# Attention-branch RMS scale moved to ScalarE square root and VectorE reciprocal, with a larger work-tile ring and nearby output-projection steps reordered

A Trainium2 kernel in Tile, reviewed for correctness before it was run.

## The reference

~~~python
import math
import jax, jax.numpy as jnp
from jax import lax
import numpy as np
D_MODEL = 1024
BATCH = 1
SEQ = 512
DEPTH = 1
D_RNN = D_MODEL // 2
N_RNN_BLOCKS = 8
RNN_BLOCK = D_RNN // N_RNN_BLOCKS
CONV_WIDTH = 4
CONV_LEFT = 2
LRU_C = 8.0
N_ATTN_HEADS = 8
HEAD_DIM = 64
D_ATTN = N_ATTN_HEADS * HEAD_DIM
DILATED_PATTERNS = ((128, 1), (512, 4), (2048, 16))
Q_BLOCK = 128
N_BUCKETS = 32
MAX_DISTANCE = 1024
D_MIX = D_RNN + D_ATTN
D_IN = 2 * D_RNN + 3 * D_ATTN
D_FF = 4 * D_MODEL
EPS = 1e-6
NEG_INF = -1e30
kernel_name = "hybrid_rglru_dilated_attn_block"
def rms_norm(x, g):
    xf = x.astype(jnp.float32)
    y = xf * lax.rsqrt(jnp.mean(xf * xf, axis=-1, keepdims=True) + EPS)
    return (y * g.astype(jnp.float32)).astype(x.dtype)
def t5_bucket(rel):
    nb = N_BUCKETS // 2
    max_exact = nb // 2
    ret = jnp.where(rel > 0, nb, 0)
    n = jnp.abs(rel)
    nf = jnp.maximum(n, 1).astype(jnp.float32)
    large = max_exact + (jnp.log(nf / max_exact) / math.log(MAX_DISTANCE / max_exact)
                         * (nb - max_exact)).astype(jnp.int32)
    large = jnp.minimum(large, nb - 1)
    return ret + jnp.where(n < max_exact, n, large)
def centred_depthwise_conv(x, w, b):
    S = x.shape[1]
    xp = jnp.pad(x, ((0, 0), (CONV_LEFT, CONV_WIDTH - 1 - CONV_LEFT), (0, 0)))
    y = b
    for k in range(CONV_WIDTH):
        y = y + xp[:, k:k + S] * w[k]
    return y
def rg_lru(x, wa, ba, wx, bx, lam, reverse):
    B, S, _ = x.shape
    xb = x.reshape(B, S, N_RNN_BLOCKS, RNN_BLOCK)
    r = jax.nn.sigmoid((jnp.einsum('bsnc,ncd->bsnd', xb, wa).reshape(B, S, D_RNN) + ba).astype(jnp.float32))
    i = jax.nn.sigmoid((jnp.einsum('bsnc,ncd->bsnd', xb, wx).reshape(B, S, D_RNN) + bx).astype(jnp.float32))
    log_a = -LRU_C * jax.nn.softplus(-lam.astype(jnp.float32)) * r
    a = jnp.exp(log_a)
    b_in = jnp.sqrt(-jnp.expm1(2.0 * log_a)) * (i * x.astype(jnp.float32))
    def combine(c1, c2):
        a1, b1 = c1
        a2, b2 = c2
        return a1 * a2, a2 * b1 + b2
    _, h = lax.associative_scan(combine, (a, b_in), reverse=reverse, axis=1)
    return h
def dilated_attention(q, k, v, rel_bias):
    B, S, H, Dh = q.shape
    nb = S // Q_BLOCK
    scale = Dh ** -0.5
    pats = []
    for window, dil in DILATED_PATTERNS:
        half = window // (2 * dil)
        offs = jnp.arange(-half, half + 1, dtype=jnp.int32) * dil
        bias = rel_bias[t5_bucket(offs)].astype(jnp.float32).T
        pats.append((offs, bias))
    q_blocks = q.reshape(B, nb, Q_BLOCK, H, Dh).transpose(1, 0, 2, 3, 4)
    def one_block(args):
        qb, n = args
        pos = n * Q_BLOCK + jnp.arange(Q_BLOCK, dtype=jnp.int32)
        outs, lses = [], []
        for offs, bias in pats:
            kpos = pos[:, None] + offs[None, :]
            valid = (kpos >= 0) & (kpos < S)
            kidx = jnp.clip(kpos, 0, S - 1)
            kg = k[:, kidx]
            vg = v[:, kidx]
            logits = jnp.einsum('bqhd,bqjhd->bhqj', qb, kg).astype(jnp.float32) * scale
            logits = logits + bias[None, :, None, :]
            logits = jnp.where(valid[None, None], logits, NEG_INF)
            lse = jax.nn.logsumexp(logits, axis=-1)
            p = jnp.exp(logits - lse[..., None])
            outs.append(jnp.einsum('bhqj,bqjhd->bqhd', p.astype(v.dtype), vg).astype(jnp.float32))
            lses.append(lse)
        w = jax.nn.softmax(jnp.stack(lses, axis=0), axis=0)
        w = jnp.transpose(w, (0, 1, 3, 2))[..., None]
        o = jnp.sum(w * jnp.stack(outs, axis=0), axis=0)
        return o.astype(q.dtype)
    out = lax.map(one_block, (q_blocks, jnp.arange(nb, dtype=jnp.int32)))
    return out.transpose(1, 0, 2, 3, 4).reshape(B, S, H * Dh)
def setup_inputs(seed: int = 0) -> dict:
    key = jax.random.key(seed)
    ks = jax.random.split(key, 24)
    f32 = jnp.float32
    def nrm(k, shape, s):
        return jax.random.normal(k, shape, f32) * s
    def gain(k, shape):
        return 1.0 + 0.02 * jax.random.normal(k, shape, f32)
    def lam(k):
        u = jax.random.uniform(k, (DEPTH, D_RNN), f32, minval=0.9, maxval=0.999)
        s = u ** (1.0 / LRU_C)
        return jnp.log(s) - jnp.log1p(-s)
    return {
        "x": jax.random.normal(ks[0], (BATCH, SEQ, D_MODEL), f32),
        "attn_norm_g": gain(ks[1], (DEPTH, D_MODEL)),
        "w_in": nrm(ks[2], (DEPTH, D_MODEL, D_IN), D_MODEL ** -0.5),
        "conv_w": nrm(ks[3], (DEPTH, CONV_WIDTH, D_RNN), CONV_WIDTH ** -0.5),
        "conv_b": nrm(ks[4], (DEPTH, D_RNN), 0.01),
        "lru_wa_fwd": nrm(ks[5], (DEPTH, N_RNN_BLOCKS, RNN_BLOCK, RNN_BLOCK), RNN_BLOCK ** -0.5),
        "lru_ba_fwd": nrm(ks[6], (DEPTH, D_RNN), 0.01),
        "lru_wx_fwd": nrm(ks[7], (DEPTH, N_RNN_BLOCKS, RNN_BLOCK, RNN_BLOCK), RNN_BLOCK ** -0.5),
        "lru_bx_fwd": nrm(ks[8], (DEPTH, D_RNN), 0.01),
        "lru_lam_fwd": lam(ks[9]),
        "lru_wa_bwd": nrm(ks[10], (DEPTH, N_RNN_BLOCKS, RNN_BLOCK, RNN_BLOCK), RNN_BLOCK ** -0.5),
        "lru_ba_bwd": nrm(ks[11], (DEPTH, D_RNN), 0.01),
        "lru_wx_bwd": nrm(ks[12], (DEPTH, N_RNN_BLOCKS, RNN_BLOCK, RNN_BLOCK), RNN_BLOCK ** -0.5),
        "lru_bx_bwd": nrm(ks[13], (DEPTH, D_RNN), 0.01),
        "lru_lam_bwd": lam(ks[14]),
        "rel_bias": nrm(ks[15], (N_BUCKETS, N_ATTN_HEADS), 0.5),
        "norm_rnn_g": gain(ks[16], (DEPTH, D_RNN)),
        "norm_attn_g": gain(ks[17], (DEPTH, D_ATTN)),
        "w_out": nrm(ks[18], (DEPTH, D_MIX, D_MODEL), D_MIX ** -0.5),
        "mlp_norm_g": gain(ks[19], (DEPTH, D_MODEL)),
        "w_up": nrm(ks[20], (DEPTH, D_MODEL, D_FF), D_MODEL ** -0.5),
        "w_down": nrm(ks[21], (DEPTH, D_FF, D_MODEL), D_FF ** -0.5),
        "final_norm_g": gain(ks[22], (D_MODEL,)),
    }
def reference(x, attn_norm_g, w_in, conv_w, conv_b,
              lru_wa_fwd, lru_ba_fwd, lru_wx_fwd, lru_bx_fwd, lru_lam_fwd,
              lru_wa_bwd, lru_ba_bwd, lru_wx_bwd, lru_bx_bwd, lru_lam_bwd,
              rel_bias, norm_rnn_g, norm_attn_g, w_out,
              mlp_norm_g, w_up, w_down, final_norm_g):
    B, S, _ = x.shape
    for l in range(DEPTH):
        h = rms_norm(x, attn_norm_g[l])
        proj = h @ w_in[l]
        xr, gate, q, k, v = jnp.split(
            proj, [D_RNN, 2 * D_RNN, 2 * D_RNN + D_ATTN, 2 * D_RNN + 2 * D_ATTN], axis=-1)
        xr = centred_depthwise_conv(xr, conv_w[l], conv_b[l])
        h_f = rg_lru(xr, lru_wa_fwd[l], lru_ba_fwd[l], lru_wx_fwd[l], lru_bx_fwd[l], lru_lam_fwd[l], False)
        h_b = rg_lru(xr, lru_wa_bwd[l], lru_ba_bwd[l], lru_wx_bwd[l], lru_bx_bwd[l], lru_lam_bwd[l], True)
        y_rnn = (h_f + h_b).astype(x.dtype) * jax.nn.gelu(gate)
        qh = q.reshape(B, S, N_ATTN_HEADS, HEAD_DIM)
        kh = k.reshape(B, S, N_ATTN_HEADS, HEAD_DIM)
        vh = v.reshape(B, S, N_ATTN_HEADS, HEAD_DIM)
        y_attn = dilated_attention(qh, kh, vh, rel_bias)
        mix = jnp.concatenate([rms_norm(y_rnn, norm_rnn_g[l]), rms_norm(y_attn, norm_attn_g[l])], axis=-1)
        x = x + mix @ w_out[l]
        h = rms_norm(x, mlp_norm_g[l])
        x = x + jnp.square(jax.nn.relu(h @ w_up[l])) @ w_down[l]
    return rms_norm(x, final_norm_g)
_drawn_inputs = setup_inputs
def setup_inputs(seed=0):
    import zlib
    import numpy as np
    out = dict(_drawn_inputs(seed))
    spreads = {}
    factors = {'lru_ba_fwd': 41.056,
     'lru_bx_fwd': 31.713,
     'lru_ba_bwd': 41.651,
     'lru_bx_bwd': 30.773,
     'norm_rnn_g': 74.933,
     'norm_attn_g': 79.315,
     'mlp_norm_g': 14.172,
     'final_norm_g': 22.615}
    for name, (base, spread) in spreads.items():
        noise = np.random.default_rng([zlib.crc32(name.encode()), seed]).standard_normal(out[name].shape)
        drawn = base * np.exp(spread * noise) if base else spread * noise
        out[name] = __import__('jax').numpy.asarray(drawn.astype(out[name].dtype))
    for name, factor in factors.items():
        out[name] = (out[name] * factor).astype(out[name].dtype)
    return out
~~~

## The kernel before

This version passed the check below.

Parts that the change does not touch are left out, as marked.

~~~python
import math
from collections import deque
from contextlib import ExitStack
import numpy as np
import concourse.bass as bass
import concourse.tile as tile
from concourse import mybir
from concourse._compat import with_exitstack
from concourse.masks import make_identity
FT = mybir.dt.float32
FR = mybir.dt.float32r
AF = mybir.ActivationFunctionType
OP = mybir.AluOpType
P = 128
S = 512
D = 1024
KD = D // P
NH = 8
DH = 64
NBUCK = 32
MAXD = 1024
PATTERNS = ((128, 1), (512, 4), (2048, 16))
EPS = 1e-6
LRU_C = 8.0
NEG = -1e30
DFF = 4096
NF = DFF // P
PRE = 6
SC = (20, 21, 22, 23, 24, 25, 26, 27, 40, 41, 43, 45, 47, 49, 51, 53)
HF = NF // 2
NQ = HF // 4
TH = S // 2
NL = 3
WN = 160
NBC = NH * 2 * S // P
NK = TH + WN
OC = (256, 640)
VEC = {}
# ... lines 39 to 44 left out
NVEC = _o
STEPS = (
    "n0 n1 n2 4:11 4:t1 n3 4:t2 4:21 4:22 4:t3 8:11 8:t1 4:t4 8:21 8:t2 8:22 8:t3 12:11 12:t1 8:t4 12:t2 12:22 12:t3 12:21 12:t4",
    "0:11 0:t1 0:21 0:t2 0:22 0:t3 8:11 8:t1 0:t4 8:21 8:t2 8:22 8:t3 12:11 12:t1 8:t4 12:21 12:t2 12:22 12:t3 4:11 4:t1 12:t4 4:t2 4:22 4:t3 4:21 4:t4")
QUADS = ((4, 8, 12), (0, 8, 12, 4))
ON_ACT = {(h, f, k) for h in range(2) for f in QUADS[h] if (h, f) != (0, 4) for k in ("21", "22", "t3", "t4")}
OSEQ = ("11", "s2", "s3", "s4", "21", "s1", "22")
def up_steps(h):
    return [("n", int(s[1:])) if s[0] == "n" else (s.split(":")[1], int(s.split(":")[0])) for s in STEPS[h].split()]
def up_quadrants(w, f):
    a = w[f:f + 4].reshape(2, 2, P, 2, S).transpose(3, 0, 2, 1, 4)
    w[f:f + 4] = a.reshape(4, P, 2 * S).copy()
def bias_layout(rel_bias):
    rel = np.arange(-(S - 1), S)
    m = np.zeros(rel.shape, np.int64)
    for window, dil in PATTERNS:
        half = window // (2 * dil)
        m += (rel % dil == 0) & (np.abs(rel) <= half * dil)
    nb = NBUCK // 2
    me = nb // 2
    n = np.abs(rel)
    nf = np.maximum(n, 1).astype(np.float32)
    large = me + (np.log(nf / np.float32(me)) / np.float32(math.log(MAXD / me))
                  * np.float32(nb - me)).astype(np.int32)
    large = np.minimum(large, nb - 1)
    bucket = np.where(rel > 0, nb, 0) + np.where(n < me, n, large)
    idx = (rel & 1) * S + (rel >> 1) + TH - 1
    keep = (m > 0) & (rel > 1 - S)
    pos = np.zeros((2 * S,), np.int64)
    pos[idx[keep]] = bucket[keep]
    logm = np.full((2 * S,), NEG, np.float32)
    logm[idx[keep]] = np.log(m[keep].astype(np.float64)).astype(np.float32)
    return np.concatenate([rel_bias[pos].T.reshape(P, NBC), np.tile(logm, NH).reshape(P, NBC)], axis=1)
@with_exitstack
def hybrid_kernel(ctx: ExitStack, tc, xw0, xw, xn, w_in, w_v, w_out, w_up, w_dn, gates, vecs, bias, fg, out):
    nc = tc.nc
    consts = ctx.enter_context(tc.tile_pool(name="consts", bufs=1))
    big = ctx.enter_context(tc.tile_pool(name="big", bufs=1))
    stream = ctx.enter_context(tc.tile_pool(name="stream", bufs=3))
    work = ctx.enter_context(tc.tile_pool(name="work", bufs=1))
    dram = ctx.enter_context(tc.tile_pool(name="dram", bufs=1, space=bass.MemoryType.DRAM))
    psum = ctx.enter_context(tc.tile_pool(name="psum", bufs=1, space=bass.MemoryType.PSUM))
    ctx.enter_context(tc.manual_schedule(engines={nc.tensor.engine, nc.scalar.engine, nc.vector.engine, nc.gpsimd.engine}))
    act = nc.scalar.activation
    stt = nc.vector.scalar_tensor_tensor
    NG = 42
    def g_(name, dt=FT, shape=(P, S)):
        return work.tile(list(shape), dt, name=name, tag="g", bufs=NG)
    def small(name, w):
        return work.tile([P, w], FT, name=name, tag="sm%d" % w, bufs=8)
    def ps_(name, tag):
        return psum.tile([P, S], FT, name=name, tag=tag, bufs={"pj": 4, "gs": 2, "et": 2}[tag])
    def f(t):
        return t.bitcast(FT)
    vt = consts.tile([P, NVEC], FT, name="vt")
    def vec(n, i):
        return vt[:, VEC[n] + i:VEC[n] + i + 1]
    epsb = consts.tile([P, 1], FT, name="epsb")
    nc.vector.memset(epsb, EPS)
    ident = consts.tile([P, P], FT, name="ident")
    make_identity(nc, ident)
    mhalf = consts.tile([P, 4], FT, name="mhalf")
    nc.gpsimd.memset(mhalf, -0.5)
    warm = consts.tile([P, 1], FT, name="warm")
    act(warm, epsb, AF.Exp)
    pwarm = ps_("pwarm", "et")
    one = nc.const_aps.tensor(1.0, [P, P], FT)
    for _ in range(8):
        nc.tensor.matmul(pwarm[:, :P], lhsT=one, rhs=one, start=True, stop=True)
    def softplus_consts():
        ts, tt = nc.gpsimd.tensor_scalar, nc.gpsimd.tensor_tensor
        lam = vt[:, VEC["lam"]:VEC["lam"] + 8]
        e8, sp, z, z2, pl = [small(n, 8) for n in ("e8", "sp8", "z8", "z28", "pl8")]
        cneg = consts.tile([P, 8], FT, name="cneg")
        chalf = consts.tile([P, 8], FT, name="chalf")
        stt(e8, lam, -1.0, lam, op0=OP.mult, op1=OP.max)
        nc.vector.tensor_scalar(sp, lam, -1.0, 0.0, op0=OP.mult, op1=OP.max)
        yield
        act(e8, e8, AF.Exp, scale=-1.0)
        yield
        nc.vector.tensor_scalar(z, e8, 2.0, None, op0=OP.add)
        nc.vector.reciprocal(z, z)
        tt(z, z, e8, op=OP.mult)
        tt(z2, z, z, op=OP.mult)
        ts(pl, z2, 1.0 / 19, 1.0 / 17, op0=OP.mult, op1=OP.add)
        for c in (15, 13, 11, 9, 7, 5, 3, 1):
            if c == 7:
                yield
            tt(pl, pl, z2, op=OP.mult)
            ts(pl, pl, 1.0 / c, None, op0=OP.add)
        tt(pl, pl, z, op=OP.mult)
        ts(pl, pl, 2.0, None, op0=OP.mult)
        tt(sp, pl, sp, op=OP.add)
        ts(cneg, sp, -LRU_C, None, op0=OP.mult)
        ts(chalf, sp, 0.5 * LRU_C, None, op0=OP.mult)
        yield cneg, chalf
    spc = softplus_consts()
    chunks = []
    chunks.extend([None] * 3)
    chunks.append(w_in[3])
    for ct in range(4, 8):
# ... lines 146 to 151 left out
    for n in range(2):
        for q in range(2):
            chunks.append(w_out[0, n, q])
    for n in OSEQ:
        chunks.append(("o", n))
    cu, cq, cd_ = {}, {}, []
    for h in range(2):
# ... lines 159 to 165 left out
        cd_.append(len(chunks))
        for a, b in (("11", "s1"), ("s2", "22"), ("s3", "21")):
            for q in range(NQ):
                chunks.extend([(h, a, q), (h, b, q)])
        chunks.extend([(h, "s4", q) for q in range(NQ)])
    C_G, C_V, C_QK, C_WO, C_WA, C_UP = 4, 8, 12, 20, 24, 31
    raws, splits = {}, {}
    st = {"rc": 0}
    def ublock(h, b, f):
        return w_up[h * HF + f + {"11": 0, "12": 1, "21": 2, "22": 3}[b]]
# ... lines 176 to 183 left out
    def wblock(h, b, q):
        return w_dn[h, int(b[1]) - 1, (int(b[0]) - 1) * NQ + q]
    plain = deque(i for i, c in enumerate(chunks) if c is not None and not (isinstance(c, tuple) and (c[1][0] in "st" or c[0] == "o" and c[1] != "11")))
    def emit_dma():
        if plain:
            i = plain.popleft()
            r = stream.tile([P, 1024], FT, name="wraw", tag="wraw", bufs=3)
# ... lines 191 to 193 left out
    ON_DVE = (4, 7, 8, 9)
# ... lines 195 to 197 left out
    def conv_hi(i):
        if i < len(chunks):
            i = swap.get(i, i)
            hi = stream.tile([P, 1024], FR, name="whi", tag="whi", bufs=4)
# ... lines 202 to 206 left out
    remade = {}
    def remake(i):
        remade[i] = [g_("wlo", FR) for _ in range(2)]
        for n, t in enumerate(remade[i]):
            act(t, raws[i][:, n * S:(n + 1) * S], AF.Copy, scale=-1.0)
        for n, t in enumerate(remade[i]):
            nc.gpsimd.dma_start(f(t), raws[i][:, n * S:(n + 1) * S], accum_op=OP.add)
    def conv_lo(i):
        if i < len(chunks):
# ... lines 216 to 220 left out
            lo = stream.tile([P, 1024], FR, name="wlo", tag="wlo", bufs=4)
# ... lines 222 to 243 left out
            elif isinstance(c, tuple) and c[1][0] == "s":
                nxt = {"s1": ("s2", "22"), "s2": ("s4", "21")}.get(c[1])
                if nxt:
                    nc.gpsimd.dma_start(r, wblock(c[0], nxt[1], c[2]), accum_op=OP.add)
                    raws[cd_[c[0]] + {"s2": 2 * NQ + 2 * c[2], "s4": 6 * NQ + c[2]}[nxt[0]]] = r
            elif i not in (C_WO + 2, C_WO + 3):
                emit_dma()
    def feed(c, k):
        if k == 2:
            conv_hi(c + 3)
        elif k == 4:
            conv_lo(c + 3)
    def feed_q(c, k):
        if k == 1:
            conv_hi(c + 3)
        elif k == 5:
            conv_lo(c + 3)
    def mm3(o, a, b, first, last, on=False):
        nc.tensor.matmul(o, lhsT=a[0], rhs=b[0], start=bool(first), stop=False, skip_group_check=on)
# ... lines 263 to 268 left out
    h_hi = big.tile([P, KD, S], FR, name="h_hi", tag="bigA")
    h_lo = big.tile([P, KD, S], FR, name="h_lo", tag="bigB")
    XW, XG = S + 3 * P, S + KD
    ag = consts.tile([P, KD], FT, name="ag")
    xwt, w3 = [], []
    for k in range(KD):
        if 4 <= k < 7:
            xwt.append(stream.tile([P, 1024], FT, name="wraw", tag="wraw", bufs=3)[:, :XW])
        else:
            xwt.append(work.tile([P, 1024], FT, name="tw", tag="tw", bufs=4)[:, :XW if k else XG + 3 * P])
# ... lines 279 to 289 left out
    def cvx(k):
# ... lines 291 to 293 left out
        if k < 2:
            c = (2 * P, 3 * P)[k]
            act(h_hi[:, k, :c], x[:, :c], AF.Copy, scale=g)
            nc.vector.tensor_scalar(h_hi[:, k, c:], x[:, c:], g, None, op0=OP.mult)
            if k == 0:
                nc.vector.tensor_copy(hi[:, :2 * P], w[:, :2 * P])
# ... lines 300 to 302 left out
        else:
            act(h_hi[:, k, :], x, AF.Copy, scale=g)
            act(hi[:, :3 * P], w, AF.Copy)
        stt(h_lo[:, k, :], x, g, f(h_hi)[:, k, :], op0=OP.mult, op1=OP.subtract)
# ... lines 307 to 346 left out
    def rstd_cols(ssc, n):
        v = small("rv", 4)
        nc.vector.tensor_scalar(v, ssc, 1.0 / n, EPS, op0=OP.mult, op1=OP.add)
        r = consts.tile([P, 4], FT, name="rcol_%d" % st["rc"])
        st["rc"] += 1
        nc.gpsimd.tensor_tensor(r, v, mhalf, op=OP.pow)
        return r
    def row_tile(cols, tag):
        pr = rows_of(lambda tt: fan(cols, tt, 1, P), tag)
        r = g_("rrow")
        act(r, pr, AF.Copy)
# ... lines 358 to 363 left out
    def row_sums(pc):
        c = small("cs", 4)
        nc.vector.tensor_reduce(c, pc.rearrange("p (t c) -> p t c", t=4), axis=mybir.AxisListType.X, op=OP.add)
        return c
    def col_sums(ss):
        t, u, c = g_("cst"), small("cu", 16), small("cs", 4)
        nc.vector.transpose(t, ss)
# ... lines 371 to 389 left out
    bt = consts.tile([P, 2 * NBC], FT, name="bt")
    nbd = dram.tile([NH, 2 * S], FT, name="nbd")
# ... lines 392 to 395 left out
    def load_tw(h, v):
        t = work.tile([P, 1024], FT, name="tw", tag="tw", bufs=4)[:, :2 * WN + TH + P]
# ... lines 398 to 410 left out
    def conv_a(t, pp):
        xr = g_("xr")
        nc.vector.tensor_tensor(in_turn(xr), by_parity(pp), by_parity(rstd), op=OP.mult)
        c = g_("xc")
        act(c, xr, AF.Identity, scale=vec("w2", t), bias=vec("cb", t))
        xrt[t], xc[t] = xr, c
    def conv_b(t):
# ... lines 418 to 428 left out
    PG = ("gs", "et", "gs", "et", "pj", "pj", "pj", "gs", "et", "gs", "et", "pj", "pj", "pj", "pj", "gs")
    def lru_gates():
        tags = iter(PG)
        for t in range(4):
            for j in range(2):
# ... lines 434 to 438 left out
                for d in range(2):
                    m = 2 * d + j
                    gact[t, m] = g_("ga")
                    act(gact[t, m], pg[d], AF.Sigmoid, bias=vec(("ba0", "bx0", "ba1", "bx1")[m], t))
    def lru_x(t):
        for m, x in ((1, xc[t]), (3, xcs.pop(t))):
# ... lines 445 to 448 left out
    def lru_exp(t):
        for d in range(2):
            r = gact[t, 2 * d]
            a = g_("la")
            act(a, r, AF.Exp, scale=cneg[:, d * 4 + t:d * 4 + t + 1])
            act(r, r, AF.Tanh, scale=chalf[:, d * 4 + t:d * 4 + t + 1])
            lru_a[t, d] = a
# ... lines 456 to 580 left out
    def step(n):
# ... lines 582 to 599 left out
        if n == 14:
            conv_hi(8)
            conv_lo(8)
        lru_hooks(n)
        if n == 20:
# ... lines 605 to 613 left out
    vs = big.tile([P, 4, S], FT, name="vs", tag="bigC")
    steps = [(k, tt) for k in range(KD) for tt in (0, 2, 3, 1)]
    for n, (k, tt) in enumerate(steps):
# ... lines 617 to 625 left out
        if k == KD - 1:
            act(vs[:, tt, :], pv[tt], AF.Copy, scale=rcol[:, tt:tt + 1])
    raw, qs_ = {}, {}
    def q_evac(p, pp):
# ... lines 630 to 635 left out
    def s_hi(p, is_k):
        if is_k:
            pool, tag = (work, "kk") if p % 2 else (big, "bigD")
            kks[p] = pool.tile([P, 2, S + TH], FR, name="kk", tag=tag, bufs=1)
# ... lines 640 to 654 left out
    QT = ((1, 0), (1, 1), (0, 0), (0, 1))
    QSEQ = (0, 3, 1, 2)
# ... lines 657 to 665 left out
    def att_e(p, u):
# ... lines 667 to 674 left out
        for e in range(2):
# ... lines 676 to 679 left out
            nc.vector.tensor_tensor_reduce(x, pss[e][:, :NK], tws[h, v][:, c0:c0 + NK], 1.0, 3.0e38, OP.add, OP.min, mn)
            act(x, x, AF.Exp, scale=-1.0, bias=mn, accum_out=zs[p][:, 4 * e + qt:4 * e + qt + 1])
            en[h][qt] = t
            if u in (1, 3):
# ... lines 684 to 716 left out
    zd = dram.tile([4, 32, P], FT, name="zd")
    def att_z(p):
        rz, zt = [work.tile([P, 32], FT, name=n, tag="zt", bufs=3) for n in ("rz", "zt")]
        z = zs.pop(p)
        nc.vector.reciprocal(rz.rearrange("p (e r q) -> p e r q", e=2, r=4),
                             bass.AP(tensor=z.tensor, offset=z.offset, ap=[z.ap[0], [4, 2], [0, 4], [1, 4]]))
        nc.vector.transpose(zt, rz)
# ... lines 724 to 736 left out
    def o_src(n, k):
        return at[k][:, tl] if n == "11" else osum[n, k]
    def o_hi(n, k):
        act(o_tiles(n)[0][:, k * TH:(k + 1) * TH], o_src(n, k), AF.Copy)
    def o_lo(n, k):
        hi, lo = osp[n]
        c = slice(k * TH, (k + 1) * TH)
        nc.vector.tensor_tensor(lo[:, c], o_src(n, k), f(hi)[:, c], op=OP.subtract)
    def o_hi2(k):
        act(o_tiles(k)[0], at[2 + k], AF.Copy)
    def o_lo2(k):
        nc.vector.tensor_tensor(osp[k][1], at[2 + k], f(osp[k][0]), op=OP.subtract)
    osb = {}
    def o_sum(n, k):
# ... lines 751 to 754 left out
        if n == "s1":
            nc.vector.tensor_tensor(o, at[k + 2][:, tr], a[:, tr], op=OP.subtract)
        elif n == "s2":
            stt(o, a[:, tl], -1.0, osum["s1", k], op0=OP.mult, op1=OP.subtract)
        elif n == "s3":
            nc.vector.tensor_tensor(o, a[:, tl], a[:, tr], op=OP.subtract)
        else:
            stt(o, osum["s2", k], -1.0, at[k + 2][:, tl], op0=OP.mult, op1=OP.subtract)
    def o_part(w, tt, k):
        if w in ("21", "s4"):
# ... lines 765 to 792 left out
    def att_a(p):
        at[p] = g_("at")
        act(at[p], yat[p], AF.Copy, scale=vec("yg", 4 + p))
    def q_thunks(p, is_k, tag="pj"):
        c = C_QK + 2 * p + is_k
# ... lines 798 to 809 left out
    def wo_thunks():
        order = [(0, tt, k) for tt in range(4) for k in range(4)] + [(1, tt, k) for h in (0, 2) for tt in range(4) for k in (h, h + 1)]
        pw = {}
        def end(n, tt):
            stt(x1[tt, n], pw[n, tt], rc[0][:, tt:tt + 1], x1[tt, n], op0=OP.mult, op1=OP.add)
        def mk(b, n, tt, k):
            def run():
# ... lines 817 to 824 left out
                if b in (3, 17, 20):
                    conv_lo(C_WO + {3: 3, 17: 4, 20: 5}[b])
                if n == 0 and tt and k == 1:
                    end(0, tt - 1)
# ... lines 829 to 832 left out
            return run
        st["wo"] = lambda tt: end(1, tt)
        return [mk(b, *o) for b, o in enumerate(order)]
    KSPLIT = {7: s_hi, 8: s_lo}
# ... lines 837 to 843 left out
    def fill(n):
        for _ in range(n):
            if fillers and fillers[0] is None:
                fillers.popleft()
                load_x()
            if fillers:
                fillers.popleft()()
    for p in range(1, 4):
        fillers.extend(q_thunks(p, 0) + q_thunks(p, 1))
    fillers.append(None)
    fillers.extend(wo_thunks())
    more = deque()
# ... lines 856 to 858 left out
    def load_x():
        xb = big.tile([P, KD, S], FT, name="x1", tag="bigA")
        ws = big.tile([P, 4, 1024], FT, name="ws", tag="bigB")
        b12, b22, b21, s1 = [ws[:, i, :] for i in range(4)]
        tt = nc.vector.tensor_tensor
        def chunk(n, t):
            raws[C_WA + OSEQ.index(n)] = t
        def x_in(g, n):
            x1[g, n] = xb[:, 2 * g + n, :]
            return lambda: nc.sync.dma_start(x1[g, n], xn[2 * g + n])
        def w_in(t, b):
            return lambda: nc.sync.dma_start(t, oblock(b))
        def sum1():
            tt(s1, b12, raws[C_WA], op=OP.add)
        def sum2():
            t = work.tile([P, 1024], FT, name="tw", tag="tw", bufs=4)
            tt(t, s1, b22, op=OP.add)
            chunk("s2", t)
            t4 = work.tile([P, 1024], FT, name="tw", tag="tw", bufs=4)
            chunk("s4", t4)
            more[1].append(lambda: tt(t4, t, b21, op=OP.add))
        def sum3():
            tt(b12, b12, b22, op=OP.add)
# ... lines 882 to 898 left out
    def hi(t):
        return lambda: y_hi(t, yrnn[t])
    def lo(t):
        return lambda: y_lo(t, yrnn.pop(t))
    def end(t):
        return lambda: rnn_end(t)
    def sq_(t):
        return lambda: rnn_sq(t)
    def add():
        y_add(0)
    def op(fn, *a):
        return lambda: fn(*a)
    plan = {(0, 0, 0): [end(0)], (0, 0, 2): [sq_(0), add], (0, 0, 3): [end(1)],
            (0, 1, 1): [sq_(1)],
# ... lines 913 to 915 left out
            (1, 3, 0): [sq_(3)], (1, 3, 2): [hi(0)], (1, 3, 3): [add, hi(1)], (2, 0, 2): [rnn_cols],
            (2, 0, 0): [lo(0), lo(1)], (2, 0, 4): [hi(2)],
            (2, 1, 2): [hi(3)], (2, 1, 4): [lo(2)], (2, 2, 3): [lo(3)]}
    for i in range(3):
        for key, (is_k, fn) in {(0, 2): (0, s_hi), (1, 0): (0, s_lo), (2, 2): (1, s_hi), (3, 0): (1, s_lo)}.items():
            plan.setdefault((i,) + key, []).append(lambda fn=fn, a=(i + 1, is_k): fn(*a))
    def beside(*key):
        for e in plan.pop(key, ()):
            e()
    for n in range(PRE):
        if n == 0:
            s_hi(0, 1)
            s_lo(0, 1)
        fill(1)
    assert not scans
    for key, fs in (((4, 1, 2), [(att_a, 2), (o_sum, "s1", 0), (o_sum, "s2", 0), (o_sum, "s3", 0), (o_sum, "s3", 1), (o_sum, "22", 0)]),
                    ((4, 2, 0), [(o_hi, "s2", 0), (o_hi, "11", 0)]), ((4, 2, 2), [(o_lo, "s2", 0), (o_lo, "11", 0)]),
                    ((4, 3, 0), [(att_q, 2), (o_hi, "11", 1), (o_hi, "s3", 0), (o_hi, "s3", 1)]), ((4, 3, 2), [(o_lo, "11", 1), (o_lo, "s3", 0)]),
                    ((4, 3, 4), [(att_y, 2), (o_lo, "s3", 1), (o_hi2, 0), (o_hi, "s1", 0), (o_hi, "22", 0)])):
        plan[key] = [op(*a) for a in fs]
    FILL = {(3, 0): (1, 1, 1, 0), (3, 1): (1, 1, 1, 0), (3, 2): (1, 1, 1, 0), (4, 0): (0, 1, 0, 0), (4, 1): (0, 1, 0, 1), (4, 2): (0, 1, 0, 0), (4, 3): (0, 1, 0, 0)}
    AVS = {(2, 2): (0,), (4, 0): (1, 2)}
    with tc.manual_schedule(engines={nc.sync.engine}):
        for i in range(5):
            for u in range(4):
                if i < 4:
                    if i == 2 and u == 2:
                        att_av(0, range(4))
                    if u % 2 == 0:
                        att_s(i, (u, u + 1))
                    if u == 2 and i < 3 or u == 0 and i:
                        for e in range(2):
                            load_tw(2 * (i + u // 2) + e, u // 2)
                if i >= 1:
                    att_t(2 * i - 2, u)
                    att_t(2 * i - 1, u)
                if i < 4:
                    att_e(i, u)
                if i >= 1:
                    att_c(2 * i - 2, u)
                    att_c(2 * i - 1, u)
                if u == 0 and i >= 1:
                    att_z(i - 1)
                for p in AVS.get((i, u), ()) if i == 4 else ():
                    att_av(p, range(4))
                beside(i, u, 0)
                fill(FILL.get((i, u), (1, 1, 1, 1))[0])
                beside(i, u, 1)
                fill(FILL.get((i, u), (1, 1, 1, 1))[1])
                if u == (1 if i == 4 else 2) and i >= 1:
                    att_zd(i - 1)
                for p in AVS.get((i, u), ()):
                    if p != 2:
                        att_y(p)
                beside(i, u, 2)
                fill(FILL.get((i, u), (1, 1, 1, 1))[2])
                beside(i, u, 3)
                fill(FILL.get((i, u), (1, 1, 1, 1))[3])
                add_x()
                beside(i, u, 4)
    assert not plan and not more
    def load_t(half, n, f0):
        t = work.tile([P, 1024], FT, name="tw", tag="tw", bufs=4)
        nc.sync.dma_start(t, ublock(half, "12", f0))
        for b in {"t1": ("11",), "t2": ("11", "22"), "t3": ()}[n]:
            nc.gpsimd.dma_start(t, ublock(half, b, f0), accum_op=OP.add)
        raws[cq[half, f0, n]] = t
    hb, hm, po = {}, {}, {}
    OEND = {"11": (0, 0), "21": (0, 0), "s1": (1, 1), "22": (0, 1), "s2": (0, 1), "s3": (1, 1), "s4": (1, 0)}
    def wo_m(w, tt, k):
        b, tag = {"21": ("c", "pj"), "s1": ("b", "pj"), "22": ("b", "pj")}.get(w, ("a", "et"))
        new = w in ("11", "21", "s1")
        if new and tt == 0 and k == 0:
            po[b] = [ps_("pwo", tag) for _ in range(2)]
        hi, lo = splits[C_WA + OSEQ.index(w)]
        sl = slice(k * S, (k + 1) * S)
        mm3(po[b][tt], o_part(w, tt, k), (hi[:, sl], lo[k] if isinstance(lo, list) else lo[:, sl]), k == 0 and new, k == 1, True)
    def wo_x(w, tt):
        b = {"21": "c", "s1": "b", "22": "b"}.get(w, "a")
        i, n = OEND[w]
        g = 2 * i + tt
        if w in ("s4", "21", "s1", "22"):
            x1n[g, n] = g_("x1n")
        stt(x1n.get((g, n), x1[g, n]), po[b][tt], (nrc if n else rc[1])[:, g:g + 1], x1[g, n], op0=OP.mult, op1=OP.add)
    def h2_t(k, tag):
        if not hb:
            hb["h"] = big.tile([P, KD, S], FR, name="h2h", tag="bigB")
            hb["l"] = [t[:, j, :] for c in ("bigC", "bigD") for t in (big.tile([P, KD // 2, S], FR, name="h2l", tag=c),) for j in range(KD // 2)]
        pt = ps_("pxt", tag)
        n, j = k // 4, k % 4
        for tt in range(4):
            nc.tensor.transpose(pt[:, tt * P:(tt + 1) * P], x1n[tt, n][:, j * P:(j + 1) * P], ident)
        act(hb["h"][:, k, :], pt, AF.Copy, scale=vec("mg", k))
        hm[k] = g_("hm")
        act(hm[k], pt, AF.Copy, scale=vec("mg", k))
    def h2_l(k):
        nc.vector.tensor_tensor(hb["l"][k], hm[k], f(hb["h"])[:, k, :], op=OP.subtract)
    fill(1)
    conv_lo(C_WA + 2)
    att_av(3, range(4))
    fill(1)
    o_sum("s1", 1)
    o_sum("s2", 1)
    o_hi("s2", 1)
    remake(C_WA + OSEQ.index("s4"))
    fill(1)
    att_y(3)
    rc[1] = rstd_cols(col_sums(ssy[1]), S)
    fill(4)
    remake(C_WA + OSEQ.index("21"))
    fill(len(fillers))
    nrc = consts.tile([P, 4], FT, name="nrc")
    nc.vector.tensor_scalar(nrc, rc[1], -1.0, None, op0=OP.mult)
    def cv(j):
        return {0: lambda: conv_hi(C_WA + j), 3: lambda: conv_lo(C_WA + j)}
    BES = {w: cv(i + 3) for i, w in enumerate(OSEQ)}
    BES["11"].update({1: lambda: (o_lo("s2", 1), o_hi2(1), remake(C_WA + OSEQ.index("s1"))), 3: lambda: (st["wo"](2), o_lo2(0))})
    BES["s2"].update({1: lambda: conv_lo(C_WA + 3), 2: lambda: o_hi("s1", 1), 3: lambda: (conv_lo(C_WA + 4), o_lo2(1))})
    BES["s3"][3] = lambda: (conv_lo(C_WA + 5), st["wo"](3))
    BES["s4"].update({1: lambda: (o_lo("s1", 0), o_sum("22", 1)), 2: lambda: o_hi("22", 1)})
    BES["21"].update({1: lambda: o_lo("s1", 1), 3: lambda: conv_lo(C_WA + 7)})
    BES["s1"].update({1: lambda: (o_lo("22", 0), o_lo("22", 1), h2_t(0, "gs")), 2: lambda: h2_t(1, "gs"), 3: lambda: (conv_lo(C_WA + 8), h2_l(0))})
    BES["22"].update({1: lambda: (h2_t(2, "gs"), h2_l(1)), 2: lambda: (h2_t(3, "gs"), conv_lo(C_WA + 9)), 3: lambda: (h2_l(2), h2_l(3))})
    for w in OSEQ:
        for i in range(4):
            tt, k = i // 2, i % 2
            wo_m(w, tt, k)
            if k == 1:
                wo_x(w, tt)
            if i in BES[w]:
                BES[w][i]()
        if w in ("s3", "s4", "21"):
            load_t(0, {"s3": "t1", "s4": "t2", "21": "t3"}[w], 4)
    h2h, h2l = hb["h"], hb["l"]
    ssn = {}
    r2 = {}
    def x1_sq(tt, n):
        s = small("ssn", 1)
        scr = g_("scr")
        act(scr, x1n[tt, n], AF.Square, accum_out=s)
        ssn[tt, n] = s
        if n == 1:
            r = consts.tile([P, 1], FT, name="r2_%d" % tt)
            nc.vector.tensor_tensor(r, ssn[tt, 0], s, op=OP.add)
            nc.vector.tensor_scalar(r, r, 1.0 / D, EPS, op0=OP.mult, op1=OP.add)
            nc.vector.reciprocal(r, r)
            r2[tt] = r
    rb, opa, opsplit, opdone = {}, {}, {}, set()
    def h2k(k):
        return (h2h[:, k, :], h2l[k])
    def up_pair(q):
        p = q % (HF // 4)
        if q < HF // 4 or not all((x, t) in rb_done for x in (p, q) for t in range(2)):
            if q >= HF // 4 or not all((p + HF // 4, t) in rb_done for t in range(2)):
                return
            q = p + HF // 4
        for n in ("s1", "s2", "s3", "22"):
            opa[n, p] = g_("as")
        a11, a21, a12, a22 = rb[p, 0], rb.pop((p, 1)), rb[q, 0], rb[q, 1]
        e, s2, s3, s4 = [opa[n, p] for n in ("s1", "s2", "s3", "22")]
        def end():
            stt(s4, s2, -1.0, a12, op0=OP.mult, op1=OP.subtract)
            opdone.add(p)
        opq.append(lambda: nc.vector.tensor_tensor(e, a22, a21, op=OP.subtract))
        opq.append(lambda: stt(s2, a11, -1.0, e, op0=OP.mult, op1=OP.subtract))
        opq.append(lambda: nc.vector.tensor_tensor(s3, a11, a21, op=OP.subtract))
        opq.append(end)
    opq = deque()
# ... lines 1084 to 1098 left out
    SUMS = ("t1", "t2", "t3", "22")
    hsd = [dram.tile([P, 1024], FT, name="hsd%d" % i) for i in range(4)]
    hsum, hsp = {}, {}
    left, right = slice(0, TH), slice(TH, S)
    def h_sums(k):
# ... lines 1104 to 1107 left out
        a, b = hm.pop(k), hm.pop(k + 4)
        e, s2, s3, s4 = [hsum[n, m][:, c] for n in SUMS]
        nc.vector.tensor_tensor(e, b[:, right], a[:, right], op=OP.subtract)
        stt(s2, a[:, left], -1.0, e, op0=OP.mult, op1=OP.subtract)
        nc.vector.tensor_tensor(s3, a[:, left], a[:, right], op=OP.subtract)
        stt(s4, b[:, left], -1.0, s2, op0=OP.mult, op1=OP.subtract)
        if k % 2:
            for i, n in enumerate(SUMS):
                nc.sync.dma_start(hsd[i][:, m * S:(m + 1) * S], hsum[n, m])
    HSEQ = [(n, m) for n in ("t1", "t2", "22", "t3") for m in range(2)]
    HJ = 20
    FGP = ((0, 32, 64, 128), (0, 32, 64, 96, 128))
    def h_load(i):
        n, m = HSEQ[i]
        if i == 6:
            st["hs"] = big.tile([P, 2, S], FT, name="hs", tag="bigA")
        hsum[n, m] = st["hs"][:, i - 6, :] if i >= 6 else g_("hs")
        nc.sync.dma_start(hsum[n, m], hsd[SUMS.index(n)][:, m * S:(m + 1) * S])
    def h_hi(n, m):
        hsp[n, m] = (g_("hh", FR), g_("hl", FR))
# ... lines 1128 to 1137 left out
    def quad_evac(kind, f0, bank, keep, on_act):
# ... lines 1139 to 1144 left out
        key = {"t3": (q + 1, 1), "21": (q, 0), "t4": (q, 1), "22": (q + 1, 0)}.get(kind)
        if key is None:
            return
        r = rb[key] = g_("a")
# ... lines 1149 to 1153 left out
        def squared():
# ... lines 1155 to 1158 left out
            elif on_act:
                act(r, r, AF.Relu, scale=1.0 if kind == "21" else -1.0)
                act(r, r, AF.Square)
            else:
# ... lines 1163 to 1166 left out
        if on_act:
            pend_sq.append((st["step"] - (kind == "t4"), squared))
        else:
            squared()
    def a_parts(w, q):
        return {"11": lambda: rb[q, 0], "21": lambda: rb[q + HF // 4, 0], "s4": lambda: rb[q + HF // 4, 1]}.get(w, lambda: opa[w, q])()
    def a_hi(w, q):
        if w == "s1":
            t = work.tile([P, 1024], FR, name="tw", tag="tw", bufs=4)
# ... lines 1176 to 1180 left out
    def a_lo(w, q):
        hi, lo = opsplit[w, q]
        nc.vector.tensor_tensor(lo, a_parts(w, q), f(hi), op=OP.subtract)
        if w in ("s1", "s2", "s3", "22"):
            del opa[w, q]
        elif w == "11":
# ... lines 1187 to 1198 left out
    def fin_r(tt):
        r = rfs[tt] = small("rf", 1)
        nc.vector.tensor_tensor(r, sso[tt, 0], sso[tt, 1], op=OP.add)
        act(r, r, AF.Sqrt, scale=1.0 / D, bias=epsb)
    def out_rows(tt):
        return out.rearrange("(n s) d -> s n d", s=2)[tt // 2, (tt % 2) * P:(tt % 2 + 1) * P]
    def fin(tt):
        r = rfs.pop(tt)
        nc.vector.reciprocal(r, r)
        o = g_("ot")
        act(o, xf[tt], AF.Copy, scale=r)
        nc.sync.dma_start(out_rows(tt)[:, S:], o)
        o = g_("ot")
        stt(o, x1n[tt, 0], r, fgt[0], op0=OP.mult, op1=OP.mult)
        nc.sync.dma_start(out_rows(tt)[:, 0:S], o)
    def fin_left(tt, p):
# ... lines 1215 to 1218 left out
        nc.vector.tensor_tensor(xf[tt, 0][:, left], x[:, left], fgt[0][:, left], op=OP.mult)
        act(b, sa, AF.Identity, scale=1.0 / D, bias=sso[tt, 1])
        return b
    def fin_right(tt, p, b):
        x, sb, r = x1n[tt, 0], small("sso", 1), small("rf", 1)
        stt(x[:, right], p[:, right], r2[tt], x[:, right], op0=OP.mult, op1=OP.add)
        nc.vector.tensor_tensor_reduce(g_("scr")[:, right], x[:, right], x[:, right], 1.0, 0.0, OP.mult, OP.add, sb)
        act(r, sb, AF.Sqrt, scale=1.0 / D, bias=b)
        nc.vector.tensor_tensor(xf[tt, 0][:, right], x[:, right], fgt[0][:, right], op=OP.mult)
        nc.vector.reciprocal(r, r)
        rows = out_rows(tt)
        o = work.tile([P, D], FT, name="tw", tag="tw", bufs=4)
        t = xf[tt, "all"]
        act(o[:, OC[1]:], t[:, OC[1]:], AF.Copy, scale=r)
        nc.scalar.dma_start(rows[:, OC[1]:], o[:, OC[1]:])
        for a, b in ((0, OC[0]), OC):
            nc.vector.tensor_scalar(o[:, a:b], t[:, a:b], r, None, op0=OP.mult)
            nc.sync.dma_start(rows[:, a:b], o[:, a:b])
    def fin_other(tt):
        fin_half(tt, 1)
        if tt == 3:
            act(sso[3, 1], sso[3, 1], AF.Identity, scale=1.0 / D, bias=epsb)
        if tt == 3:
            t = work.tile([P, D], FT, name="tw", tag="tw", bufs=4)
# ... lines 1243 to 1252 left out
    def load_s3(half, q):
        t = work.tile([P, 1024], FT, name="tw", tag="tw", bufs=4)
        nc.sync.dma_start(t, wblock(half, "12", q))
        nc.gpsimd.dma_start(t, wblock(half, "22", q), accum_op=OP.add)
        raws[cd_[half] + 4 * NQ + 2 * q] = t
    ts = None
    nr2 = {}
    for half in range(2):
# ... lines 1261 to 1266 left out
        if half == 0:
# ... lines 1268 to 1285 left out
            conv_hi(c0 + 4)
            conv_lo(c0 + 4)
            for i in (0, 1):
                up_evac(i, pu[i])
            conv_hi(c0 + 5)
            conv_lo(c0 + 5)
            up_evac(2, pu[2])
        def scale_neg():
            nonlocal ts
            ts = big.tile([P, NQ, 1024], FT, name="ts", tag="bigA")
            for tt in range(4):
                nr2[tt] = consts.tile([P, 1], FT, name="nr2_%d" % tt)
                nc.vector.tensor_scalar(nr2[tt], r2[tt], -1.0, None, op0=OP.mult)
        def next_a():
            if todo and todo[0][1] in ready:
# ... lines 1301 to 1316 left out
        def up_step(kind, f0, late):
# ... lines 1318 to 1323 left out
            for n in range(8):
# ... lines 1325 to 1328 left out
                feed(c, n)
                if n == 3 and pend_sq and pend_sq[0][0] < st["step"] - 1:
                    pend_sq.popleft()[1]()
                if (f0, kind, n) in late:
# ... lines 1333 to 1343 left out
        def xt(tt, n):
            return lambda: x1_sq(tt, n)
        def load_1(q):
            def run():
                nonlocal ts
                if half == 1 and q == 0:
                    ts = big.tile([P, NQ, 1024], FT, name="ts", tag="bigA")
# ... lines 1351 to 1354 left out
        for f0, f1 in zip(qs, qs[1:]):
            late[f0, "t2", 0] = lambda f1=f1: load_t(half, "t1", f1)
            late[f0, "22", 0] = lambda f1=f1: load_t(half, "t3", f1)
        if half == 0:
            late.update({(4, "11", 0): split_h("t2", 0), (4, "11", 5): split_h("t2", 1), (4, "t1", 1): split_h("22", 0), (4, "t1", 6): split_h("22", 1),
                         (3, 1): split_h("t3", 0), (3, 6): split_h("t3", 1),
                         (4, "t1", 4): xt(0, 1), (3, 3): xt(1, 0), (4, "21", 4): xt(1, 1), (4, "t2", 4): xt(2, 0), (4, "22", 4): xt(2, 1),
                         (4, "t3", 4): xt(3, 0), (8, "11", 5): xt(3, 1), (8, "21", 5): scale_neg})
        else:
            late.update({(0, "11", 1): split_h(*HSEQ[6]), (0, "t1", 1): split_h(*HSEQ[7])})
        if half == 0:
            late[8, "t3", 4], late[12, "11", 4], late[12, "t2", 1], late[12, "t2", 7] = [load_1(q) for q in range(4)]
        else:
            late[12, "t3", 4], late[4, "11", 4], late[4, "t2", 1], late[4, "t2", 7] = [load_1(q) for q in range(4)]
        for kind, f0 in up_steps(half)[start:]:
            ready = set(opdone)
            st["step"] = st.get("step", 0) + 1
            if kind == "n":
                up_tile(f0, late)
# ... lines 1374 to 1382 left out
        def evac(w, tt, p):
            if w == "11":
                add(p, 0, tt, 0)
            elif w == "s1":
                add(p, 1, tt, 1)
            elif w == "s2":
                add(p, 0, tt, 1)
            elif w == "22":
# ... lines 1391 to 1483 left out
def kernel(**inputs):
# ... lines 1485 to 1524 left out
    for n, arr in arrs.items():
        feed["in_%s_dram" % n] = arr
        args.append(nc.dram_tensor("in_%s_dram" % n, arr.shape, mybir.dt.from_np(arr.dtype),
                                   kind="ExternalInput").ap())
    args.append(nc.dram_tensor("out_0_dram", (S, D), FT, kind="ExternalOutput").ap())
# ... lines 1530 to 1534 left out
~~~

## The change

The change takes the attention branch's reciprocal RMS off the GpSimd power path: a ScalarE `Sqrt` with the mean scale and epsilon folded in, then a VectorE reciprocal. A dummy `Sqrt` on `warm` at step (4, 0), after the last softmax exponential, brings the activation table in early. The negated copy `nrc` and `o_lo2(0)` move to later places in the output-projection sequence, so that the scale does not hold up the first products. The shared `g` ring grows from 42 to 45 slots to give the overlapping stages more room.

~~~diff
--- before.py
+++ after.py
@@ -86,9 +86,9 @@
     psum = ctx.enter_context(tc.tile_pool(name="psum", bufs=1, space=bass.MemoryType.PSUM))
     ctx.enter_context(tc.manual_schedule(engines={nc.tensor.engine, nc.scalar.engine, nc.vector.engine, nc.gpsimd.engine}))
     act = nc.scalar.activation
     stt = nc.vector.scalar_tensor_tensor
-    NG = 42
+    NG = 45
     def g_(name, dt=FT, shape=(P, S)):
         return work.tile(list(shape), dt, name=name, tag="g", bufs=NG)
     def small(name, w):
         return work.tile([P, w], FT, name=name, tag="sm%d" % w, bufs=8)
@@ -957,8 +957,10 @@
                 if u == 0 and i >= 1:
                     att_z(i - 1)
                 for p in AVS.get((i, u), ()) if i == 4 else ():
                     att_av(p, range(4))
+                if (i, u) == (4, 0):
+                    act(warm, epsb, AF.Sqrt)
                 beside(i, u, 0)
                 fill(FILL.get((i, u), (1, 1, 1, 1))[0])
                 beside(i, u, 1)
                 fill(FILL.get((i, u), (1, 1, 1, 1))[1])
@@ -1019,19 +1021,23 @@
     o_hi("s2", 1)
     remake(C_WA + OSEQ.index("s4"))
     fill(1)
     att_y(3)
-    rc[1] = rstd_cols(col_sums(ssy[1]), S)
+    yss = col_sums(ssy[1])
     fill(4)
     remake(C_WA + OSEQ.index("21"))
     fill(len(fillers))
     nrc = consts.tile([P, 4], FT, name="nrc")
-    nc.vector.tensor_scalar(nrc, rc[1], -1.0, None, op0=OP.mult)
+    rc[1] = consts.tile([P, 4], FT, name="rcy")
+    act(rc[1], yss, AF.Sqrt, scale=1.0 / S, bias=epsb)
+    nc.vector.reciprocal(rc[1], rc[1])
     def cv(j):
         return {0: lambda: conv_hi(C_WA + j), 3: lambda: conv_lo(C_WA + j)}
     BES = {w: cv(i + 3) for i, w in enumerate(OSEQ)}
-    BES["11"].update({1: lambda: (o_lo("s2", 1), o_hi2(1), remake(C_WA + OSEQ.index("s1"))), 3: lambda: (st["wo"](2), o_lo2(0))})
-    BES["s2"].update({1: lambda: conv_lo(C_WA + 3), 2: lambda: o_hi("s1", 1), 3: lambda: (conv_lo(C_WA + 4), o_lo2(1))})
+    def rc_neg():
+        nc.vector.tensor_scalar(nrc, rc[1], -1.0, None, op0=OP.mult)
+    BES["11"].update({1: lambda: (o_lo("s2", 1), o_hi2(1), remake(C_WA + OSEQ.index("s1"))), 3: lambda: (rc_neg(), st["wo"](2))})
+    BES["s2"].update({1: lambda: (o_lo2(0), conv_lo(C_WA + 3)), 2: lambda: o_hi("s1", 1), 3: lambda: (conv_lo(C_WA + 4), o_lo2(1))})
     BES["s3"][3] = lambda: (conv_lo(C_WA + 5), st["wo"](3))
     BES["s4"].update({1: lambda: (o_lo("s1", 0), o_sum("22", 1)), 2: lambda: o_hi("22", 1)})
     BES["21"].update({1: lambda: o_lo("s1", 1), 3: lambda: conv_lo(C_WA + 7)})
     BES["s1"].update({1: lambda: (o_lo("22", 0), o_lo("22", 1), h2_t(0, "gs")), 2: lambda: h2_t(1, "gs"), 3: lambda: (conv_lo(C_WA + 8), h2_l(0))})
~~~

## The check

The check is the build for the chip, then a run in the instruction-level simulator with its race detector on. The run must end, and the outputs must be finite and agree with the reference within bounds. The ways it can end:

A. it passes
B. a data race: two accesses to the same memory (SBUF, PSUM or DRAM) that nothing orders, a PSUM bank conflict among them
C. a semaphore race: a wait that different increments can meet, or an increment or clear that is not ordered with a wait and can change what the wait sees
D. deadlock or hang: instructions wait on each other for ever, whether the build finds the cycle, the simulator stops, or the run times out
E. NaN or inf turns up in an output or on the way
F. wrong values: finite, but they differ from the reference by more than the check allows
G. a read of memory that was never written or still holds another tile's data, or an access out of bounds
H. the build refuses the kernel: no space, an operand or instruction that the hardware rules do not allow, or a check of the builder such as low-precision accumulation
I. the chip stops the program with an error

## The review, before the run

**SBUF space, the least certain place.** `NG = 45` adds three [128, 512] fp32 slots, or 6 KiB per partition.
- The visible large tags are bigA 16, bigB 16, bigC 8 and bigD 8 KiB. Then come `wraw` 12, `whi` 16, `wlo` 16, `tw` 16 and `kk` 6 KiB. With `g` at 90 KiB the sum is 204 KiB.
- The Trainium skill's SBUF page leaves about 208 KiB on trn2 after the descriptor scratch, so 4096 bytes remain.
- The small tiles are `ident` 512, `bt` 512, `vt` about 256, `zt` 384, four `small` tags about 1280, and 18 minimum-size constants. The total is near 3.5 KiB.
- That fits narrowly. A hidden tag of 1 KiB or more, such as `fgt` kept in `consts`, would make the build refuse the kernel. The visible code puts row-sized temporaries in `g` or `tw`.

**Order of `rc[1]`.** `yss = col_sums(ssy[1])` is reduced on VectorE. The ScalarE `act(rc[1], yss, AF.Sqrt, ...)` reads it, and `nc.vector.reciprocal` works in place. Tile puts the waits on these edges.
- The first visible reader is `wo_x("11", 0)`, traced later.
- The fillers run in between call `end`, which reads `rc[0]`, so no visible filler needs `rc[1]` early.
- `yss` is one of eight `sm4` buffers, and no visible code in `fill(4)`, `remake` or the remaining fillers takes enough of them to run out of slots.

**`nrc`.** It is first written by `rc_neg()` in `BES["11"][3]`. `OEND` gives "11" n = 0, so "11" reads only `rc[1]`. The first reader of `nrc` is `wo_x("s2", 0)`, after `i == 3` of "11". The write therefore precedes the read, and both are on VectorE.

**`o_lo2(0)` moved to `BES["s2"][1]`.** It writes `osp[0][1]`. Going by `o_part`'s `if w in ("21", "s4")`, the readers are "s4" and "21", two or more groups later.
- Between the old and new places come `conv_hi(C_WA + 4)`, two `wo_m` and `wo_x("s2", 0)`.
- None of these visibly opens a `g` tile, because `x1n` is made only for "s4", "21", "s1" and "22". The first-write order in the tag is unchanged.
- `at[2]` lives a little longer, but nothing waiting for its slot stands ahead of `o_lo2(0)`. Three extra slots loosen this further.

**BES overrides.** `BES["11"][3]` already replaced `conv_lo(C_WA + 3)`, which `BES["s2"][1]` still calls. `BES["s2"][3]` still calls `conv_lo(C_WA + 4)`. No split is lost or repeated.

**Warm activation.** `act(warm, epsb, AF.Sqrt)` rewrites a constant tile nobody reads, and `epsb` was set at the start. `att_e` runs only for `i < 4`, so no softmax `Exp` follows. The real `Sqrt` does not depend on this dummy, since a table is loaded before every activation that needs one.

**PSUM.** Banks, start flags and tags are untouched. Groups "11", "s2", "s3" and "s4" still accumulate in `po["a"]`, and each `wo_x` still follows its `wo_m`.

**Numerics.** `Sqrt(yss/512 + EPS)` followed by a reciprocal is the same quantity as `(yss/512 + EPS)` to the power -0.5. The argument is positive. The final norm already uses `AF.Sqrt` with `epsb` and a reciprocal.

**Deadlock.** The new ScalarE instruction waits only on earlier VectorE work, and the reciprocal waits only on it. Program order across engines has no cycle.

Chances: A 80%, B 2%, C 1%, D 3%, E 1%, F 3%, G 1%, H 8%, I 1%.

Forecast: A

## The result

The version passed the check. It also gave the right result on a Trainium2 chip.

## An earlier try

An earlier version of this change was refused by the build:

~~~text
ValueError: Not enough space for pool "work" with 117.625 kb per partition, max_allocated=0 in MemoryType.SB. There was 114.03125 kb per partition left
  Pool allocated at kernel.py:84
  line 1531, in kernel: hybrid_kernel(tc, *args)
~~~

From that version to this one:

~~~diff
--- before.py
+++ after.py
@@ -81,19 +81,19 @@
     consts = ctx.enter_context(tc.tile_pool(name="consts", bufs=1))
     big = ctx.enter_context(tc.tile_pool(name="big", bufs=1))
     stream = ctx.enter_context(tc.tile_pool(name="stream", bufs=3))
     work = ctx.enter_context(tc.tile_pool(name="work", bufs=1))
     dram = ctx.enter_context(tc.tile_pool(name="dram", bufs=1, space=bass.MemoryType.DRAM))
     psum = ctx.enter_context(tc.tile_pool(name="psum", bufs=1, space=bass.MemoryType.PSUM))
     ctx.enter_context(tc.manual_schedule(engines={nc.tensor.engine, nc.scalar.engine, nc.vector.engine, nc.gpsimd.engine}))
     act = nc.scalar.activation
     stt = nc.vector.scalar_tensor_tensor
-    NG = 47
+    NG = 45
     def g_(name, dt=FT, shape=(P, S)):
         return work.tile(list(shape), dt, name=name, tag="g", bufs=NG)
     def small(name, w):
         return work.tile([P, w], FT, name=name, tag="sm%d" % w, bufs=8)
     def ps_(name, tag):
         return psum.tile([P, S], FT, name=name, tag=tag, bufs={"pj": 4, "gs": 2, "et": 2}[tag])
     def f(t):
         return t.bitcast(FT)
     vt = consts.tile([P, NVEC], FT, name="vt")
@@ -952,18 +952,20 @@
                 if i < 4:
                     att_e(i, u)
                 if i >= 1:
                     att_c(2 * i - 2, u)
                     att_c(2 * i - 1, u)
                 if u == 0 and i >= 1:
                     att_z(i - 1)
                 for p in AVS.get((i, u), ()) if i == 4 else ():
                     att_av(p, range(4))
+                if (i, u) == (4, 0):
+                    act(warm, epsb, AF.Sqrt)
                 beside(i, u, 0)
                 fill(FILL.get((i, u), (1, 1, 1, 1))[0])
                 beside(i, u, 1)
                 fill(FILL.get((i, u), (1, 1, 1, 1))[1])
                 if u == (1 if i == 4 else 2) and i >= 1:
                     att_zd(i - 1)
                 for p in AVS.get((i, u), ()):
                     if p != 2:
                         att_y(p)
@@ -1014,29 +1016,33 @@
     conv_lo(C_WA + 2)
     att_av(3, range(4))
     fill(1)
     o_sum("s1", 1)
     o_sum("s2", 1)
     o_hi("s2", 1)
     remake(C_WA + OSEQ.index("s4"))
     fill(1)
     att_y(3)
-    rc[1] = rstd_cols(col_sums(ssy[1]), S)
+    yss = col_sums(ssy[1])
     fill(4)
     remake(C_WA + OSEQ.index("21"))
     fill(len(fillers))
     nrc = consts.tile([P, 4], FT, name="nrc")
-    nc.vector.tensor_scalar(nrc, rc[1], -1.0, None, op0=OP.mult)
+    rc[1] = consts.tile([P, 4], FT, name="rcy")
+    act(rc[1], yss, AF.Sqrt, scale=1.0 / S, bias=epsb)
+    nc.vector.reciprocal(rc[1], rc[1])
     def cv(j):
         return {0: lambda: conv_hi(C_WA + j), 3: lambda: conv_lo(C_WA + j)}
     BES = {w: cv(i + 3) for i, w in enumerate(OSEQ)}
-    BES["11"].update({1: lambda: (o_lo("s2", 1), o_hi2(1), remake(C_WA + OSEQ.index("s1"))), 3: lambda: (st["wo"](2), o_lo2(0))})
-    BES["s2"].update({1: lambda: conv_lo(C_WA + 3), 2: lambda: o_hi("s1", 1), 3: lambda: (conv_lo(C_WA + 4), o_lo2(1))})
+    def rc_neg():
+        nc.vector.tensor_scalar(nrc, rc[1], -1.0, None, op0=OP.mult)
+    BES["11"].update({1: lambda: (o_lo("s2", 1), o_hi2(1), remake(C_WA + OSEQ.index("s1"))), 3: lambda: (rc_neg(), st["wo"](2))})
+    BES["s2"].update({1: lambda: (o_lo2(0), conv_lo(C_WA + 3)), 2: lambda: o_hi("s1", 1), 3: lambda: (conv_lo(C_WA + 4), o_lo2(1))})
     BES["s3"][3] = lambda: (conv_lo(C_WA + 5), st["wo"](3))
     BES["s4"].update({1: lambda: (o_lo("s1", 0), o_sum("22", 1)), 2: lambda: o_hi("22", 1)})
     BES["21"].update({1: lambda: o_lo("s1", 1), 3: lambda: conv_lo(C_WA + 7)})
     BES["s1"].update({1: lambda: (o_lo("22", 0), o_lo("22", 1), h2_t(0, "gs")), 2: lambda: h2_t(1, "gs"), 3: lambda: (conv_lo(C_WA + 8), h2_l(0))})
     BES["22"].update({1: lambda: (h2_t(2, "gs"), h2_l(1)), 2: lambda: (h2_t(3, "gs"), conv_lo(C_WA + 9)), 3: lambda: (h2_l(2), h2_l(3))})
     for w in OSEQ:
         for i in range(4):
             tt, k = i // 2, i % 2
             wo_m(w, tt, k)
~~~

## Which parts matter

Each of these was run through the same check:

- the change without its part at lines 90 to 90 (from `NG = 42`) of the kernel before: passed the check
- the change without its part at lines 961 to 961 (from `beside(i, u, 0)`) of the kernel before: passed the check

## Why

**Space in SBUF decides.** Each `g` slot is [128, 512] fp32, or 2 KiB per partition.
- The refused build, with `NG = 47`, needed 117.625 KiB for pool "work" and had 114.03125 KiB left. Two slots fewer need 113.625 KiB, so `NG = 45` fits with 0.40625 KiB, or 416 bytes, to spare. The two versions seem to allocate the same otherwise, since `rcy` has the shape of the `rcol_` tile that `rstd_cols` made.
- The 113.625 KiB agrees with the visible tags: 90 for `g`, 16 for `tw`, 6 for `kk`, 0.375 for `zt` and 1.25 for the four `small` tags, if each slot of those is padded to at least 32 bytes.
- The small slip is one more slot. `NG = 46` would need 115.625 KiB and be refused. This was not run.
- The version with `NG = 42` and the rest of the change passed, so the three extra slots are not needed to pass the check, a deadlock at build included.

**`rc[1]` has a new producer on two engines.** `yss = col_sums(ssy[1])` starts on VectorE with `nc.vector.transpose(t, ss)`; the rest of `col_sums` is left out of the listing. `act(rc[1], yss, AF.Sqrt, scale=1.0 / S, bias=epsb)` reads it on ScalarE, and `nc.vector.reciprocal(rc[1], rc[1])` works in place. All three are traced in that order, and Tile puts the waits on the edges. The first visible use is `wo_x("11", 0)` in the loop over `OSEQ`, later in the code. A filler that read `rc[1]` before the assignment would have been the slip. The visible `end` takes its scale from `rc[0]`, not `rc[1]`.

**`nrc` is written later than before.** `rc_neg()` now runs from `BES["11"][3]`. `OEND["11"]` is `(0, 0)`, so group "11" uses `rc[1]`. `OEND["s2"]` is `(0, 1)`, so the first reader of `nrc` is `wo_x("s2", 0)` at `i == 1` of "s2", after every step of "11". The margin is two trips of the inner loop. Had `rc_neg()` been placed in `BES["s2"][1]`, `wo_x("s2", 0)` of the same trip would already have read `nrc`, because `wo_x` comes before `BES[w][i]()`. That would be a read of unwritten memory. It was not run.

**`o_lo2(0)` moves to `BES["s2"][1]`.** It writes `osp[0][1]`. `o_part` is mostly left out, but its test `if w in ("21", "s4")` points to readers in "s4" and "21". "s4" starts only after "s2" and "s3" have ended. If so, a move past the first `wo_m` of "s4" would have broken it. That was not run.

**The override dictionaries keep every split.** `BES["11"][3]` already replaced `conv_lo(C_WA + 3)` before the change, and `BES["s2"][1]` still issues it. `BES["s2"][3]` still issues `conv_lo(C_WA + 4)`. Dropping one of these while moving `o_lo2(0)` was the likely editing mistake.

**The early `Sqrt` on `warm` is not needed for the result.** The version without `act(warm, epsb, AF.Sqrt)` passed. Nothing visible reads `warm`.

**Numerics.** The old path formed `yss/512 + EPS` and raised it to -0.5. The new one takes the square root of the same sum and then its reciprocal. Omitting `scale=1.0 / S` would have changed `rc[1]` by a factor of about the square root of 512.

**Not settled.** No run isolates the square root, the move of `nrc` or the move of `o_lo2(0)`. They were run only together. No run shown gives a time, so whether the early table load or the extra slots help is open.

## On a chip

This version also gave the right result on a Trainium2 chip, so nothing remains open for that run. In general the accuracy of `Sqrt` on silicon is worth a run: the Trainium skill's ScalarE page gives its table a loose generation budget and a measured error of at most 58 ULP on [1, 2). Whether the simulator models that table is not shown.

## The review in hindsight

The forecast was right, and the step that decided it was the space count under "SBUF space". Its figures for the work pool, 90 for `g` plus 16, 6, 384 bytes and about 1280 bytes, add up to the 113.625 KiB that the refused build implies for 45 slots. The spare that its figures imply, about half a KiB, is close to the real 416 bytes.

One sentence there is loose: "A hidden tag of 1 KiB or more, such as `fgt` kept in `consts`, would make the build refuse the kernel." By the review's own numbers, 4096 bytes less near 3.5 KiB, anything above about half a KiB would already be too much. The sentence is true as written, but the limit it names is about twice the real one. The place was named correctly as the least certain.

The trace of `nrc` was another sound step. It used `OEND` to show that "11" reads only `rc[1]`, and placed `rc_neg()` before `wo_x("s2", 0)`.

## What to carry to other kernels

When a change raises the slot count of a shared ring, multiply the slot size out and compare it with the space left per partition: here 47 slots were refused and 45 fit with 416 bytes to spare. When a small scale tile is written later than before, list its readers group by group and check, within a loop trip, whether the read or the hook comes first. Running the change with one part left out shows what the check does not need: here it passed without the extra slots, and in another run without the early activation.
